# A change to a kernel

A Trainium2 kernel in raw Bass. Each change is traced through the code before it is run; then its result is given, and at the end why.

## The inputs

From the reference program:

~~~python
D_MODEL = 1024
BATCH = 1
SEQ = 256
DEPTH = 2
GRID_W = 64
CTX_LEN = 256
N_MOD = 6
NORM_EPS = 1e-6
NEG_INF = -1e30
ROPE_BASE = 10000.0
Q_BLOCK = 128
A_HEAD_DIM = 64
A_HEADS = D_MODEL // (2 * A_HEAD_DIM)
A_WIDTH = A_HEADS * A_HEAD_DIM
WIN_ROWS_MAX = 8
WIN_COLS = 16
B_WIDTH = D_MODEL // 2
B_CONV = 31
C_WIDTH = D_MODEL // 2
C_CONV = 3
D_QK_DIM = 64
D_V_DIM = 2 * D_QK_DIM
D_HEADS = D_MODEL // (4 * D_QK_DIM)
D_QK_COLS = D_HEADS * 2 * D_QK_DIM
D_WIDTH = D_HEADS * D_V_DIM
EVEN_IN = 3 * A_WIDTH + 2 * B_WIDTH
EVEN_OUT = A_WIDTH + B_WIDTH
ODD_IN = 3 * C_WIDTH + 2 * D_QK_COLS + D_WIDTH
ODD_OUT = C_WIDTH + D_WIDTH
N_GROUPS = 4
EXPERTS_PER_GROUP = 8
N_EXPERTS = N_GROUPS * EXPERTS_PER_GROUP
TOP_K = 2
D_EXPERT = D_MODEL // 4
N_EVEN = (DEPTH + 1) // 2
N_ODD = DEPTH // 2
kernel_name = "hybrid_natten_conformer_shortconv_diffattn_hmoe_dit"
_drawn_inputs = setup_inputs
def setup_inputs(seed: int = 0) -> dict:
    key = jax.random.key(seed)
    ks = iter(jax.random.split(key, 32))
    def nrm(shape, scale):
        return jax.random.normal(next(ks), shape, jnp.float32) * scale
    return {
        "x": nrm((BATCH, SEQ, D_MODEL), 1.0),
        "c": nrm((BATCH, D_MODEL), 1.0),
        "ctx": nrm((BATCH, CTX_LEN, D_MODEL), 1.0),
        "c_ctx": nrm((D_MODEL,), 1.0),
        "w_mod": nrm((DEPTH, D_MODEL, N_MOD * D_MODEL), D_MODEL ** -0.5),
        "b_mod": nrm((DEPTH, N_MOD * D_MODEL), 0.02),
        "norm_mix": 1.0 + nrm((DEPTH, D_MODEL), 0.05),
        "norm_ffn": 1.0 + nrm((DEPTH, D_MODEL), 0.05),
        "norm_final": 1.0 + nrm((D_MODEL,), 0.05),
        "even_w_in": nrm((N_EVEN, D_MODEL, EVEN_IN), D_MODEL ** -0.5),
        "even_w_out": nrm((N_EVEN, EVEN_OUT, D_MODEL), EVEN_OUT ** -0.5),
        "even_rpb": nrm((N_EVEN, A_HEADS, 2 * WIN_ROWS_MAX - 1, 2 * WIN_COLS - 1), 0.02),
        "even_dw": nrm((N_EVEN, B_CONV, B_WIDTH), B_CONV ** -0.5),
        "even_dw_b": nrm((N_EVEN, B_WIDTH), 0.01),
        "even_ln_g": 1.0 + nrm((N_EVEN, B_WIDTH), 0.05),
        "even_ln_b": nrm((N_EVEN, B_WIDTH), 0.01),
        "odd_w_in": nrm((N_ODD, D_MODEL, ODD_IN), D_MODEL ** -0.5),
        "odd_w_out": nrm((N_ODD, ODD_OUT, D_MODEL), ODD_OUT ** -0.5),
        "odd_conv": nrm((N_ODD, C_CONV, C_WIDTH), C_CONV ** -0.5),
        "odd_lambda": nrm((N_ODD, 4, D_QK_DIM), 0.1),
        "odd_subln": 1.0 + nrm((N_ODD, D_V_DIM), 0.05),
        "moe_wg": nrm((DEPTH, D_MODEL, N_GROUPS), D_MODEL ** -0.5),
        "moe_bg": nrm((DEPTH, N_GROUPS), 0.01),
        "moe_we": nrm((DEPTH, D_MODEL, N_EXPERTS), D_MODEL ** -0.5),
        "moe_be": nrm((DEPTH, N_EXPERTS), 0.01),
        "moe_w1": nrm((DEPTH, N_EXPERTS, D_MODEL, D_EXPERT), D_MODEL ** -0.5),
        "moe_w3": nrm((DEPTH, N_EXPERTS, D_MODEL, D_EXPERT), D_MODEL ** -0.5),
        "moe_w2": nrm((DEPTH, N_EXPERTS, D_EXPERT, D_MODEL), D_EXPERT ** -0.5),
    }
def setup_inputs(seed=0):
    import zlib
    import numpy as np
    out = dict(_drawn_inputs(seed))
    spreads = {}
    factors = {'even_rpb': 3.094, 'odd_subln': 2.754}
    for name, (base, spread) in spreads.items():
        noise = np.random.default_rng([zlib.crc32(name.encode()), seed]).standard_normal(out[name].shape)
        drawn = base * np.exp(spread * noise) if base else spread * noise
        out[name] = jnp.asarray(drawn.astype(out[name].dtype))
    for name, factor in factors.items():
        out[name] = (out[name] * factor).astype(out[name].dtype)
    return out
~~~

## The kernel

This version passes the check below. Parts that the changes do not touch are left out, as marked.

~~~python
from contextlib import ExitStack
import numpy as np
import concourse.bass as bass
from concourse import mybir
F32 = mybir.dt.float32
I32 = mybir.dt.int32
F16 = mybir.dt.float16
ALU = mybir.AluOpType
ACT = mybir.ActivationFunctionType
AX = mybir.AxisListType
P = 128
D = 1024
# ... lines 13 to 28 left out
EXPERTS = GROUPS * PER_GROUP
# ... lines 30 to 32 left out
PER_LOOP = 4
CAP = 64
# ... lines 35 to 37 left out
BANKS = 8
C_ID, C_SWAP, C_TRI, C_ONE, C_PLACE, C_IOTA, C_VAL, C_POW, C_OFF = 0, 128, 256, 384, 512, 544, 608, 624, 656
# ... lines 40 to 82 left out
def psum_plan():
    jobs, placed = [], {}
    def add(name, who, wide=1, bank=None):
# ... lines 86 to 88 left out
        for (t, h), bank in LATE_BANKS.items():
# ... lines 90 to 204 left out
    plan, drained, last_of_bank, at = {}, {"act": 0, "dve": 0}, {}, 0
    for n, (name, who, wide) in enumerate(jobs):
# ... lines 207 to 213 left out
        plan[name] = dict(n=n, bank=banks[0], wide=wide, full=n + 1, who=who, drained=drained[who],
# ... lines 215 to 225 left out
    for name, slots in (("mod01", 4), even[0], ("mod00", 4), *even[1:], ("mod", 4 * len(MOD_ORDER)), ("mod12", 4),
                        ("out0", 4), ("moe0", MOE_SLOTS[0]), ("in1", 6), ("mod15", 4), ("conv1", 6), ("out1", 4),
                        ("moe1", MOE_SLOTS[1])):
# ... lines 229 to 251 left out
def trunk(nc, A):
    plan = psum_plan()
    at = slots_before()
    ctx = ExitStack()
    with ctx:
        def sb(name, shape, dt=F32):
            return ctx.enter_context(nc.sbuf_tensor(name, shape, dt))
        def sem(name):
            return ctx.enter_context(nc.semaphore(name))
        X = sb("X", [P, 4, D])
        ring = sb("ring", [P, RING, SLOT])
        RH = sb("RH", [P, 4096])
        RT = sb("RT", [P, 4096])
# ... lines 265 to 274 left out
        RM = sb("RM", [P, 2288])
# ... lines 276 to 283 left out
        ps = ctx.enter_context(nc.psum_tensor("ps", [P, BANKS, 512], F32))
        ident = const[:, C_ID:C_ID + P]
        swap = const[:, C_SWAP:C_SWAP + P]
        ones = const[:, C_ONE:C_ONE + P]
        iota = const[:, C_IOTA:C_IOTA + CAP]
        H = RH[:, :].rearrange("p (t d) -> p t d", t=4)
# ... lines 290 to 305 left out
        DP = RAB[:, 2048:4096].rearrange("p (n k) -> p n k", n=4)
        Z = RM[:, :].rearrange("p (c s t) -> p c s t", c=4, s=2)
        SQ = RM[:, 0:2048].rearrange("p (c t) -> p c t", c=4)
        SG = PR
        SD = PR[:, 0, :]
        CU = RM[:, 0:4 * (SEQ + 2)].rearrange("p (c t) -> p c t", c=4)
        CC = RM[:, 1032:1032 + 1024].rearrange("p (c t) -> p c t", c=4)
# ... lines 313 to 318 left out
        spare = [RAB[:, 0:2048], RAB[:, 2048:4096], G[:, :, :].rearrange("p s d -> p (s d)"), BIASF[:, :],
                 mod_rows[:, :, :].rearrange("p v n -> p (v n)"), RM[:, 0:SLOT],
                 X[:, 2:4, :].rearrange("p t d -> p (t d)")]
        back = [RAB[:, 0:2048], RAB[:, 2048:4096], RH[:, 2048:4096], RM[:, 0:2048]]
        XG = RH[:, 0:2048].rearrange("p (b d) -> p b d", b=4)
        YS = RH[:, 2048:3072].rearrange("p (b d) -> p b d", b=2)
        XGX, YSX = RH[:, 3072:3584], RH[:, 3584:4096]
        XT = RT[:, 0:1024].rearrange("p (b j a s) -> p b j a s", b=2, j=4, a=2)
        XTX = RT[:, 1024:1536].rearrange("p (j a s) -> p j a s", j=4, a=2)
        SA = RT[0:CAP, 1536:2048].rearrange("p (b f) -> p b f", b=2)
        HID = RT[0:CAP, 2048:2560].rearrange("p (b f) -> p b f", b=2)
        SAX, HIDX = RT[0:CAP, 2560:2816], RT[0:CAP, 2816:3072]
        HT = RT[:, 3456:3968].rearrange("p (b f s) -> p b f s", b=4, f=2)
        HTX = RT[:, 3328:3456].rearrange("p (f s) -> p f s", f=2)
# ... lines 333 to 356 left out
        shift32 = RM[:, 2 * 572 + PAD:2 * 572 + PAD + 256].rearrange("p (c n) -> p c n", c=NCH)
        shift_rows = RM[:, 3 * 572 + PAD:3 * 572 + PAD + 256]
        first_shift = small[:, 208:212]
        sumsq_parts = small[:, 176:208].rearrange("p (l t b) -> p l t b", l=2, t=4)
        def temp(at, *shape):
            n = int(np.prod(shape))
            names = "abcd"[:len(shape)]
            return RM[:, at:at + n].rearrange(f"p ({' '.join(names)}) -> p {' '.join(names)}",
                                              **{k: v for k, v in zip(names, shape)})
        logits = temp(0, 4, GROUPS + EXPERTS)
        chosen = RM[:, 144:208].bitcast(F16).rearrange("p (t e) -> p t e", t=4)
# ... lines 368 to 374 left out
        gmax, least, gsum = [temp(1000 + 4 * i, 4) for i in range(3)]
        rank_of = temp(1020, 8)
        count = temp(1032, EXPERTS)
# ... lines 378 to 383 stand in the diff
        dve_drained = sem("dve_drained")
        landed = [sem(f"landed{i}") for i in range(RING)]
        ring_free = sem("ring_free")
# ... lines 387 to 415 left out
        h_stored = sem("h_stored")
        router_exp = sem("router_exp")
        router_max = sem("router_max")
# ... lines 419 to 424 stand in the diff
        scattered = [sem(f"scattered{i}") for i in range(2)]
        xT_full, xT_ready = sem("xT_full"), sem("xT_ready")
        up_full, gate_ready, hid_ready = sem("up_full"), sem("gate_ready"), sem("hid_ready")
# ... lines 428 to 448 left out
        tiles_of = {0: 4, 1: 2}
        tokens = [P * tiles_of[l] for l in (0, 1)]
# ... lines 451 to 455 left out
        xu_mix = [8, 8 + 8 + 4]
        xu_moe = [8 + 8, 8 + 8 + 4 + 4]
        def hT_drained(eng, k):
# ... lines 459 to 464 stand in the diff
            return ps[:, bank, :] if wide == 1 else ps[:, bank:bank + wide, :]
        def full(eng, *name):
            eng.wait_ge(psum_full, plan[name]["full"])
            return bank_of(name)
        def drained(eng, *name):
            job = plan[name]
            eng.wait_ge(act_drained if job["who"] == "act" else dve_drained, job["drained"])
# ... lines 472 to 475 left out
        def extra_counts(eng, l, i):
            word = eng.value_load(extra_i[0:1, l, i:i + 1] if isinstance(i, int) else
                                  extra_i[0:1, l, bass.ds(i, 1)], min_val=0, max_val=4095)
            return [(word >> (3 * q)) & 7 for q in range(PER_LOOP)]
        def load_result_gate(eng):
            for half in (0, 1):
                eng.dma_start(GY[CAP * half:CAP * (half + 1), :],
                              gate_row[1, 5][0:1, 512 * half:512 * (half + 1)].broadcast_to([CAP, 512])).then_inc(ld_gate[1, 5], 16)
        def load_gate(eng, l, v):
            streams = (LATENT, CONTEXT)[:2 - l]
            eng.wait_ge(gate_stored[l, v], 16 * len(streams))
            for s in streams:
                eng.dma_start(G[:, s, :], gate_row[l, v][s:s + 1, :].broadcast_to([P, D])).then_inc(ld_gate[l, v], 16)
# ... lines 489 to 508 left out
        def router_weights(eng, l):
# ... lines 510 to 515 left out
            eng.dma_start(RB[:, 0:GROUPS], A["moe_bg"][l:l + 1, :].broadcast_to([P, GROUPS])).then_inc(ld_router[l], 16)
            eng.dma_start(RB[:, GROUPS:], A["moe_be"][l:l + 1, :].broadcast_to([P, EXPERTS])).then_inc(ld_router[l], 16)
# ... lines 518 to 521 left out
            def step(ins, wait=True):
                count[0] += 1
                ins.then_inc(semaphore, 1)
                if wait:
                    eng.wait_ge(semaphore, count[0])
# ... lines 527 to 530 left out
        def _(sp):
# ... lines 532 to 558 left out
            def experts(l):
                base = at[f"moe{l}"]
                assert slots_filled[0] == base
                def weight(slot, landing, i, q, k):
                    e = i * PER_LOOP + q
                    one = slice(e, e + 1) if isinstance(e, int) else bass.ds(e, 1)
# ... lines 565 to 616 left out
                if l == 0:
                    sp.wait_ge(gathered[1], 16)
                    next_in_ring(2)
                else:
                    sp.wait_ge(h_stored, 16 * 6)
# ... lines 622 to 627 stand in the diff
                        in_ring(e // PER_LOOP, e % PER_LOOP, k)
                with sp.Fori(PEELED, LAST_GROUP) as i:
                    for q in range(PER_LOOP):
# ... lines 631 to 640 left out
                else:
                    sp.dma_start(GF, A["norm_final"].rearrange("(o d) -> o d", o=1).broadcast_to([P, D])).then_inc(ld_final, 16)
# ... lines 643 to 667 left out
            sp.dma_start(LAMROW, A["odd_lambda"].rearrange("o a b -> o (a b)").broadcast_to([P, 256])).then_inc(ld_lam, 16)
# ... lines 669 to 706 left out
        def _(pe):
# ... lines 708 to 739 left out
            def warm(name, n):
                for before in plan[name]["before"]:
                    drained(pe, *before)
                for _ in range(n):
                    pe.matmul(bank_of(name)[:, BLK:2 * BLK], ident, const[:, 0:BLK], start=True, stop=True)
# ... lines 745 to 796 left out
            def token_logits(l, t):
# ... lines 798 to 800 left out
                for p in (0, 64):
                    mm = pe.matmul(bank[:, 0:n], LT[:, t, :], ident[:, p:p + n], start=(p == 0), stop=(p == 64))
                close(mm)
            def tile_rows(l, t):
                for a in (0, 1):
                    bank = open_bank("h2", l, t, a)
                    for j in range(4):
                        mm = pe.transpose(bank[:, P * j:P * (j + 1)], hT[:, 4 * a + j, P * t:P * (t + 1)], ident)
# ... lines 809 to 817 left out
            def norm_and_logits(l, early, half):
# ... lines 819 to 831 left out
                if not early:
                    warm(("lgT", l, 0), 3)
# ... lines 834 to 837 left out
            def ranks(l):
                T = tiles_of[l]
                bank = open_bank("rank", l)
                pe.wait_ge(one_hot, l + 1)
                M, tri, every = chosen, zero_one[:, 0, :], zero_one[:, 1, :]
                for t in range(T):
# ... lines 844 to 848 left out
                for t in range(T):
                    mm = pe.matmul(bank[:, EXPERTS * 4:EXPERTS * 5], every, M[:, t, :],
                                   start=(t == 0), stop=(t == T - 1))
                close(mm)
            def slot_rows(l, part):
                T = tiles_of[l]
                n_blocks = T * P // CAP
                bank = open_bank("slots", l, part)
                def rows(out, at, v):
                    for n in range(2 * T):
                        for half in (0, 1):
                            mm = pe.matmul(out[CAP * half:CAP * (half + 1), :], at[:, n, :],
                                           rows_of[:, n, v, :].rearrange("p v e -> p (v e)"),
                                           start=(n == 0), stop=(n == 2 * T - 1))
# ... lines 863 to 868 left out
                for b in range(n_blocks):
                    pe.wait_ge(slot_hot, before + b + 2)
                    vs = slice(0, 2) if b else slice(1, 2)
                    out = bank[:, EXPERTS * (2 * b - 1):EXPERTS * (2 * b + 1)] if b else bank[:, 0:EXPERTS]
                    mm = rows(out, at_slot[:, (b + 1) % 2, :, :], vs)
# ... lines 874 to 879 stand in the diff
                n0, base = EXPERTS * l, at[f"moe{l}"]
                def emptied(bank):
                    names = list(plan)[:plan["slots", l, 1]["n"] + 1]
# ... lines 883 to 889 stand in the diff
                        mm = pe.transpose(ps[:, b, P * j:P * (j + 1)], XG[:, q % 4, j:512:4], ident)
                        if j == 0:
                            freed(mm)
                    mm.then_inc(xT_full, 1)
                def weight(i, q, k, wait=True):
                    if isinstance(i, int) and (PER_LOOP * i + q, k) in SPARE[l]:
# ... lines 896 to 903 left out
                def U(i, q, start=False):
                    n, b = i * PER_LOOP + (n0 + q), q % 2
# ... lines 906 to 909 left out
                    up(w, lambda c: XT[:, b, c % 4, c // 4, :], ps[:, 2 + b, :]).then_inc(up_full, 1)
                def up(w, xt, bank):
                    for c in range(NCH):
                        for k in (0, 1):
                            mm = pe.matmul(bank[CAP * k:CAP * (k + 1), 0:BLK], xt(c),
                                           w[k][:, BLK * c:BLK * (c + 1)], start=(c == 0), stop=(c == NCH - 1))
                    return mm
                def Hd(i, q):
                    n, b = i * PER_LOOP + (n0 + q), q % 2
                    pe.wait_ge(hid_ready, n + 1)
                    pe.sem_inc(pe_passed, 1)
                    for f in (0, 1):
                        mm = pe.transpose(ps[:, 4, 128 * b + CAP * f:128 * b + CAP * (f + 1)],
                                          HID[:, b, f:BLK:2], ident[0:CAP, 0:CAP])
# ... lines 924 to 926 left out
                def Dn(i, q):
                    n, b = i * PER_LOOP + (n0 + q), q % 2
                    pe.wait_ge(hidT_ready, n + 1)
                    w = weight(i, q, 2)
                    down(w, lambda f: HT[:, q % 4, f, :], ps[:, 5 + b, :]).then_inc(y_full, 1)
                def down(w, ht, bank):
                    for f in (0, 1):
                        for k in (0, 1):
                            mm = pe.matmul(bank[CAP * k:CAP * (k + 1), :], ht(f),
# ... lines 936 to 939 left out
                def more(i, q, count):
                    w = [weight(i, q, k, wait=False) for k in (0, 1)]
                    bank = ps[:, 7, :]
                    with pe.If(count > 0):
                        with pe.Fori(0, count):
# ... lines 945 to 948 left out
                            for j in range(4):
                                mm = pe.transpose(bank[:, P * j:P * (j + 1)], XGX[:, j:512:4], ident)
# ... lines 951 to 955 left out
                            for f in (0, 1):
                                mm = pe.transpose(bank[:, CAP * f:CAP * (f + 1)], HIDX[:, f:BLK:2],
                                                  ident[0:CAP, 0:CAP])
# ... lines 959 to 961 left out
                def used(i, q, ks):
                    free(sum(not isinstance(i, int) or (PER_LOOP * i + q, k) not in SPARE[l] for k in ks))
                def step(i, q, count, ahead=True):
                    if ahead:
                        T(*job_after(i, q, 1))
                    Hd(i, q - 1)
                    U(i, q)
                    if isinstance(i, int) and (i, q) == (LAST_GROUP, 1):
                        pe.wait_ge(late_ready, l + 1)
                    more(i, q, count)
                    used(i, q, (0, 1))
                    Dn(i, q - 1)
                    used(i, q - 1, (2,))
                def late_slots():
                    bank = ps[:, 7, :]
                    pe.wait_ge(x_y_ready, pe.snap(extras))
                    pe.wait_ge(late_hot_ready, l + 1)
                    for t in (0, 1):
                        for e in (0, 1):
                            at_bank = P * (2 * t + e)
                            mm = pe.transpose(bank[:, at_bank:at_bank + P], late_hot[:, t, e, :], ident)
                            freed(mm)
                    mm.then_inc(late_full, 1)
                def late_results():
                    banks = {(t, h): open_bank("late", l, t, h) for t, h in LATE_BANKS}
                    pe.wait_ge(late_ready, l + 1)
                    for t in LATE_TILES:
                        for e, expert in enumerate(LATE):
                            pe.wait_ge(y_ready, n0 + expert + 1)
                            for h in (0, 1):
                                p = slice(CAP * h, CAP * (h + 1))
                                mm = pe.matmul(banks[t, h], late_T[p, t, e, :], YS[p, expert % 2, :],
                                               start=(e == 0), stop=False)
                                freed(mm)
                        for h in (0, 1):
# ... lines 997 to 1009 stand in the diff
                more(0, 0, c[0])
                used(0, 0, (0, 1))
                for q in range(1, PER_LOOP):
# ... lines 1013 to 1030 left out
                pe.wait_ge(y_ready, n0 + EXPERTS)
# ... lines 1032 to 1036 left out
            warm(("u", 0, 0), 2)
            columns_of(0, 1)
            warm(("u", 0, 0), 2)
# ... lines 1040 to 1051 left out
            for name in plan["u", 0, 1]["before"]:
# ... lines 1053 to 1075 left out
            for ft in (0, 1):
                mm = pe.matmul(bank[:, 8 * ft:8 * ft + 8].rearrange("p (j s) -> p j s", j=4), shift_rows[:, P * ft:P * (ft + 1)],
                               ident.rearrange("p (j k) -> p j k", j=4)[:, :, 0:2], start=True, stop=True)
# ... lines 1079 to 1082 left out
            for c in range(4):
                mm = pe.transpose(bank[:, 40 * c:40 * c + 37], chan_rows[0:37, P * c:P * (c + 1)], ident[0:37, 0:37])
# ... lines 1085 to 1113 left out
            def probs_T(n):
                bank = open_bank("PT", n)
                pe.wait_ge(probs_ready, n + 1)
                for hh in (0, 1):
                    for kt in range(0 if n % 4 < 2 else 2, 4):
                        mm = pe.transpose(bank[:, hh, P * kt:P * (kt + 1)], PROBS[n % 3][:, hh, P * kt:P * (kt + 1)], ident)
# ... lines 1120 to 1182 left out
                mixed_half(1, h)
            transpose_tile(1, 3)
            transpose_tile(1, 2)
# ... lines 1186 to 1193 stand in the diff
                banks = [open_bank("xT", s, i) for i in range(4)]
                for t in (2 * s + 1, 2 * s):
                    pe.wait_ge(x_normed, h_before[2] + NORM_ORDER[2].index(t) + 1)
                    for i in range(4):
                        for r in (0, 1):
                            c, at_t = 2 * i + r, SEQ * r + P * (t % 2)
                            mm = pe.transpose(banks[i][:, at_t:at_t + P], H[:, t, P * c:P * (c + 1)], ident)
# ... lines 1201 to 1212 left out
            def diff_probs_T(n):
                bank = open_bank("DPT", n)
                pe.wait_ge(probs_ready, UNITS + n + 1)
                for kt in range(4):
                    mm = pe.transpose(bank[:, P * kt:P * (kt + 1)], DP[:, 2 * (n % 2), P * kt:P * (kt + 1)], ident)
# ... lines 1218 to 1228 left out
            def projected(what, b):
                w = slot(in1[what, b])
                tok = SEQ if what == "dq" else TOK
                for ft in (0, 1):
                    bank = open_bank(what, b, ft)
                    first = b == 0 and ft == 0
                    close(by_feature(bank[:, 0:tok], w, ft, hT[:, :, 0:tok],
                                     stream=(LATENT if what == "dq" else CONTEXT) if first else None))
# ... lines 1237 to 1252 left out
            warm(("xT", LATENT, 0), 10)
# ... lines 1254 to 1284 left out
            for t, h in banks:
                for before in plan["out", 1, t, h]["before"]:
                    drained(pe, *before)
                out_of(banks[t, h], CV, range(4), w, t, h)
            for g in (0, 1):
                bank = open_bank("DT", g)
                for n in range(4):
                    pe.wait_ge(o_scaled, 4 * g + n + 1)
                    mm = pe.transpose(bank[:, P * n:P * (n + 1)], OD[:, 4 * g + n, :], ident)
# ... lines 1294 to 1299 left out
                    free(2)
            for h in (0, 1):
                mixed_half(1, h)
            norm_and_logits(1, (), lambda h: mixed_half(0, h))
# ... lines 1304 to 1313 stand in the diff
            step = chained(act, act_step)
            def drain(out, bank, func=ACT.Copy, **kw):
                act.activation(out, bank, func, **kw).then_inc(act_drained, 1)
            for s, name in ((LATENT, "c"), (CONTEXT, "c_ctx")):
# ... lines 1318 to 1332 left out
            def first_norm_tile(t):
                act.wait_ge(ld_x if t < 2 else ld_ctx, 16)
                step(act.activation(H[:, t, :], X[:, t, :], ACT.Square, accum_out=sumsq[:, 0, t:t + 1]))
                act.activation(root[:, 0, t:t + 1], sumsq[:, 0, t:t + 1], ACT.Sqrt,
                               scale=1.0 / D, bias=eps).then_inc(norm_root, 1)
            def squares_of(l, t, h, after=False):
                T, part = tiles_of[l], sumsq_parts[:, l, t, :]
                k = 2 + 2 * l if after else 1 + 2 * l
                place = NORM_ORDER[k].index(t)
                act.wait_ge(x_updated, (xu_moe if after else xu_mix)[l] - 2 * T + 2 * place + h + 1)
                half = slice(512 * h, 512 * (h + 1))
                junk = back[t][:, D * h:D * h + 512] if after and t != 2 else H[:, t, half]
# ... lines 1345 to 1350 left out
            def combine_pair(l, first):
                units = [(t, h) for t in TILE_ORDER[tiles_of[l]][first:first + 2] for h in (0, 1)]
                if first:
# ... lines 1354 to 1385 left out
            def tile_rows(l, t):
                for a in (0, 1):
                    drain(H[:, t, 512 * a:512 * (a + 1)], full(act, "h2", l, t, a))
                drained(act, "h2", l, t, 1)
                act.dma_start(hrow[l][2 * P * t:2 * P * (t + 1), :].rearrange("(p r) d -> p (r d)", r=2),
                              H[:, t, :]).then_inc(h_stored, 16)
# ... lines 1392 to 1408 left out
            act.reg_mov(extras, 0)
            def experts(l):
                n0 = EXPERTS * l
# ... lines 1412 to 1418 stand in the diff
                    act.wait_ge(up_full, n + 1)
                    act.activation(SA[:, b, :], ps[0:CAP, 2 + b, 0:BLK], ACT.Silu).then_inc(gate_ready, 1)
                def copy_y(i, q):
                    n, b = i * PER_LOOP + (n0 + q), q % 2
                    act.wait_ge(y_full, n + 1)
                    act.wait_ge(scattered[b], (i * 2 + (n0 + q) // 2) * 16)
                    if isinstance(i, int) and PER_LOOP * i + q == 1:
                        act.wait_ge(late_zeroed, 32)
                    act.activation(YS[:, b, :], ps[:, 5 + b, :], ACT.Copy).then_inc(y_ready, 1)
                def late_slots():
                    act.wait_ge(late_full, l + 1)
                    act.activation(late_T.rearrange("p t e n -> p (t e n)"), ps[:, 7, :], ACT.Copy).then_inc(late_ready, 1)
                def more(q, count):
                    bank = ps[:, 7, :]
                    with act.If(count > 0):
                        with act.Fori(0, count):
# ... lines 1435 to 1437 left out
                            act.activation(XTX.rearrange("p j a s -> p (j a s)"), bank, ACT.Copy).then_inc(x_xT_ready, 1)
                            act.wait_ge(x_up_full, x)
                            act.activation(SAX, bank[0:CAP, 0:BLK], ACT.Silu).then_inc(x_gate_ready, 1)
                            if l == 0:
                                act.wait_ge(x_y_full, x)
                                act.activation(YSX, bank, ACT.Copy).then_inc(x_y_ready, 1)
                def one(i, q, count, ahead=True):
                    if ahead:
                        copy_xT(*job_after(i, q, 1))
                    silu(i, q)
# ... lines 1448 to 1453 stand in the diff
                act.wait_ge(extra_ready, l + 1)
                c = extra_counts(act, l, 0)
                more(0, c[0])
# ... lines 1457 to 1509 left out
            for what, b, _ in EVEN_BLOCKS[1:]:
# ... lines 1511 to 1514 left out
                for f in (0, 1):
# ... lines 1516 to 1524 left out
                    elif what == "q":
                        bank = full(act, what, b, f)
                        act.activation(rows_reversed(QK[:, 2 * b + f, 0:SEQ]), bank[:, 0:SEQ].rearrange("p (r t) -> p r t", t=GRID_W),
                                       ACT.Copy, scale=A_DIM ** -0.5)
# ... lines 1529 to 1586 left out
            def diff_exps(n):
                act.wait_ge(max_ready, UNITS + n + 1)
                for m in (0, 1):
                    drain(DP[:, 2 * (n % 2) + m, :], ps[:, plan["DS", n, m]["bank"], :], ACT.Exp,
# ... lines 1591 to 1633 left out
            for i, t in enumerate(TILE_ORDER[2]):
                for h in (0, 1):
                    half = slice(512 * h, 512 * (h + 1))
                    act.wait_ge(final_ready, 2 * i + h + 1)
                    act.dma_start(A["out"][0, P * t:P * (t + 1), half], H[:, t, half]).then_inc(stored, 16)
        @block.vector
        def _(dve):
# ... lines 1641 to 1659 left out
            def normed_tile(k, t):
                dve.wait_ge(norm_root, h_before[k] + NORM_ORDER[k].index(t) + 1)
                step(dve.reciprocal(rstd[:, k, t:t + 1], root[:, k, t:t + 1]))
                dve.tensor_scalar(H[:, t, :], X[:, t, :], rstd[:, k, t:t + 1], None, ALU.mult).then_inc(x_normed, 1)
# ... lines 1664 to 1685 left out
            def gated_half(l, t, h):
                i = 2 * NORM_ORDER[1 + 2 * l].index(t) + h
                before = xu_mix[l] - 2 * tiles_of[l]
# ... lines 1689 to 1700 left out
            def norm_and_logits(l, early):
# ... lines 1702 to 1707 left out
                rest = slice(1, tiles_of[l])
# ... lines 1709 to 1714 left out
            def group_choice(l, ts):
# ... lines 1716 to 1720 left out
                step(dve.tensor_tensor(rarg[:, ts, :], g, gmax[:, ts].unsqueeze(2).broadcast_to(of_group), ALU.subtract))
                step(dve.scalar_tensor_tensor(out=gc, in0=rarg[:, ts, :], scalar=0.0,
                                              in1=const[:, C_FALL:C_FALL + GROUPS].unsqueeze(1).broadcast_to(of_group),
                                              op0=ALU.is_ge, op1=ALU.mult))
                step(dve.tensor_reduce(least[:, ts], gc, AX.X, ALU.max))
                step(dve.tensor_tensor(gh, gc, least[:, ts].unsqueeze(2).broadcast_to(of_group), ALU.not_equal))
                step(dve.scalar_tensor_tensor(out=masked[:, ts, :].rearrange("p t (g e) -> p t g e", g=GROUPS),
                                              in0=gh.unsqueeze(3).broadcast_to([P, n, GROUPS, PER_GROUP]), scalar=NEG,
                                              in1=logits[:, ts, GROUPS:].rearrange("p t (g e) -> p t g e", g=GROUPS),
                                              op0=ALU.mult, op1=ALU.add))
            def group_choice_of(l, t):
# ... lines 1732 to 1738 left out
                step(dve.tensor_tensor(masked[:, t, :].rearrange("p (g e) -> p g e", g=GROUPS),
                                       ghot[:, t, :].unsqueeze(2).broadcast_to([P, GROUPS, PER_GROUP]),
                                       logits[:, t, GROUPS:].rearrange("p (g e) -> p g e", g=GROUPS), ALU.add))
                step(dve.tensor_scalar(rarg[:, t, :], g, gmax[:, t:t + 1], None, ALU.subtract), wait=False)
            def two_choices(ts):
                for t in range(ts.start, ts.stop):
# ... lines 1745 to 1750 left out
                    step(dve.tensor_tensor(choices[:, :, t, :], cand[:, t, :].unsqueeze(1).broadcast_to([P, 2, EXPERTS]),
                                           best_keys[:, t, 0:2].unsqueeze(2).broadcast_to([P, 2, EXPERTS]), ALU.is_equal))
            def route(l):
                T = tiles_of[l]
                group_choice_of(l, 0)
                two_choices(slice(0, 1))
                dve.tensor_tensor(chosen[:, 0:T, :], first_choice[:, 0:T, :], second_choice[:, 0:T, :],
                                  ALU.add).then_inc(one_hot, 1)
                dve.tensor_tensor(rarg[:, 4, 0:T], best[:, 0:T, 1], best[:, 0:T, 0], ALU.subtract).then_inc(router_max, 1)
                for k in (0, 1):
                    step(dve.tensor_tensor(rows_of[:, k * T:(k + 1) * T, :, :],
                                           choices[:, k, 0:T, :].unsqueeze(2).broadcast_to([P, T, 2, EXPERTS]),
# ... lines 1763 to 1768 stand in the diff
                done(dve.tensor_copy(count[0:1, :], bank[0:1, EXPERTS * 4:EXPERTS * 5]))
                step.sync()
                step(dve.tensor_reduce(rank_of[:, 0:2 * T].rearrange("p (k t) -> p k t", k=2), ranked[:, :, 0:T, :], AX.X, ALU.add))
                n_blocks = T * P // CAP
                hots = (0, NBLK + 1)[l]
                def hot(j):
# ... lines 1775 to 1777 left out
                    dve.scalar_tensor_tensor(
                        out=at_slot[:, j % 2, 0:2 * T, :],
                        in0=rank_of[:, 0:2 * T].unsqueeze(2).broadcast_to([P, 2 * T, CAP]), scalar=float(-CAP * b),
                        in1=(iota[:, ::-1] if j == 1 else iota).unsqueeze(1).broadcast_to([P, 2 * T, CAP]), op0=ALU.add,
                        op1=ALU.is_equal).then_inc(slot_hot, 1)
                hot(0)
                hot(1)
                bank = full(dve, "slots", l, 0)
# ... lines 1786 to 1791 left out
                drained(dve, "rank", l)
                step(dve.scalar_tensor_tensor(out=over, in0=count[0:1, :].unsqueeze(2).broadcast_to(every), scalar=1.0 / CAP,
                                              in1=iota[0:1, 1:n_blocks].unsqueeze(1).broadcast_to(every),
                                              op0=ALU.mult, op1=ALU.is_gt))
                step(dve.tensor_tensor(over, over, const[0:1, C_POW:C_POW + EXPERTS].unsqueeze(2).broadcast_to(every), ALU.mult))
                step(dve.tensor_reduce(words[0:1, :], over.rearrange("p (w q) b -> p w (q b)", q=PER_LOOP), AX.X, ALU.add))
                bank = full(dve, "slots", l, 1)
# ... lines 1799 to 1803 left out
                drained(dve, "slots", l, 1)
                dve.tensor_copy(extra_i[0:1, l, :], words[0:1, :]).then_inc(extra_ready, 1)
                dve.wait_ge(router_exp, l + 1)
                step(dve.tensor_reduce(gsum[:, 0:T], rexp[:, 0:T, :], AX.X, ALU.add))
                step(dve.scalar_tensor_tensor(out=gsum[:, 0:T], in0=rexp[:, 4, 0:T], scalar=1.0, in1=gsum[:, 0:T],
                                              op0=ALU.add, op1=ALU.mult))
                step(dve.reciprocal(topw[:, 0:T, 0], gsum[:, 0:T]))
                dve.wait_ge(extra_ready, l + 1)
                step(dve.tensor_tensor(topw[:, 0:T, 1], rexp[:, 4, 0:T], topw[:, 0:T, 0], ALU.mult))
                of_late, of_token = choices[:, :, 0:2, LATE[0]:EXPERTS], [P, 2, 2, 2]
                step(dve.tensor_tensor(late_by_choice[:, 0, :, :, :], of_late, topw[:, 0:2, :].rearrange("p t k -> p k t")
                                       .unsqueeze(3).broadcast_to(of_token), ALU.mult), wait=False)
                step(dve.tensor_tensor(late_by_choice[:, 1, :, :, :], of_late, rank_of[:, 0:2 * T]
                                       .rearrange("p (k t) -> p k t", k=2)[:, :, 0:2].unsqueeze(3).broadcast_to(of_token), ALU.mult))
# ... lines 1818 to 1820 left out
            def experts(l):
                n0 = EXPERTS * l
                def hidden(i, q):
                    n, b = i * PER_LOOP + (n0 + q), q % 2
                    dve.wait_ge(gate_ready, n + 1)
                    dve.tensor_tensor(HID[:, b, :], SA[:, b, :], ps[CAP:P, 2 + b, 0:BLK], ALU.mult).then_inc(hid_ready, 1)
                def copy_hT(i, q):
                    n, b = i * PER_LOOP + (n0 + q), q % 2
                    dve.wait_ge(hidT_full, n + 1)
                    dve.tensor_copy(HT[:, q % 4, :, ::-1], ps[:, 4, P * b:P * (b + 1)]
                                    .rearrange("p (f s) -> p f s", f=2)).then_inc(hidT_ready, 1)
                def more(q, count):
                    bank = ps[:, 7, :]
                    with dve.If(count > 0):
                        with dve.Fori(0, count):
# ... lines 1836 to 1838 left out
                            dve.tensor_tensor(HIDX, SAX, bank[CAP:P, 0:BLK], ALU.mult).then_inc(x_hid_ready, 1)
# ... lines 1840 to 1844 left out
                def gated_y(i, q):
                    n, b = i * PER_LOOP + (n0 + q), q % 2
                    dve.wait_ge(y_full, n + 1)
                    dve.wait_ge(scattered[b], (i * 2 + (n0 + q) // 2) * 16)
                    if isinstance(i, int) and PER_LOOP * i + q == 1:
                        dve.wait_ge(late_zeroed, 64)
                    dve.tensor_tensor(YS[:, b, :], ps[:, 5 + b, :], GY, ALU.mult).then_inc(y_ready, 1)
# ... lines 1852 to 2059 left out
            def diff_normalise(n):
# ... lines 2061 to 2063 left out
                k, first, second = 2 * (n % 4), DP[:, 2 * (n % 2), :], DP[:, 2 * (n % 2) + 1, :]
# ... lines 2065 to 2133 left out
        def _(pool):
# ... lines 2135 to 2138 left out
            pool.memset(RM[:, :], 0.0).then_inc(z_clear, 1)
# ... lines 2140 to 2155 left out
            def experts(l):
                n0 = EXPERTS * l
                pool.wait_ge(h_stored, 16 * (4 if l == 0 else 6))
                drained(pool, "slots", l, 0)
                def first_gather(q):
                    pool.indirect_dma_start(out=XG[:, q, :], out_offset=None, in_=hrow[l],
                                            in_offset=bass.IndirectOffsetOnAxis(ap=idx[:, 0, 0, q:q + 1], axis=0),
                                            bounds_check=2 * tokens[l] - 1, oob_is_err=False).then_inc(gathered[q], 16)
                def gather(i, q):
                    n = i * PER_LOOP + (n0 + q)
                    pool.wait_ge(xT_full, n - 3)
                    e = i * PER_LOOP + q
                    col = idx[:, 0, 0, e:e + 1] if isinstance(e, int) else idx[:, 0, 0, bass.ds(e, 1)]
# ... lines 2169 to 2171 left out
                    pool.indirect_dma_start(out=XG[:, q % 4, :], out_offset=None, in_=hrow[l],
                                            in_offset=bass.IndirectOffsetOnAxis(ap=GIDX[q % 4], axis=0),
                                            bounds_check=2 * tokens[l] - 1, oob_is_err=False).then_inc(gathered[q % 4], 16)
                def scatter(i, q):
                    n, b = i * PER_LOOP + (n0 + q), q % 2
                    pool.wait_ge(y_ready, n + 1)
                    e = i * PER_LOOP + q
                    col = idx[:, 0, 1, e:e + 1] if isinstance(e, int) else idx[:, 0, 1, bass.ds(e, 1)]
# ... lines 2180 to 2185 left out
                def late_zeros():
                    step(pool.memset(YS[:, 1, :], 0.0))
                    for e in LATE:
                        pool.indirect_dma_start(out=pair_out[l],
                                                out_offset=bass.IndirectOffsetOnAxis(ap=idx[:, 0, 1, e:e + 1], axis=0),
                                                in_=YS[:, 1, :], in_offset=None, bounds_check=4 * tokens[l] - 1,
                                                oob_is_err=False).then_inc(late_zeroed, 16)
# ... lines 2193 to 2225 left out
                def one(i, q, counts, first=False):
                    more(i, q, counts[q])
                    if q + 1 < PER_LOOP:
                        ahead(i, q + 1, counts[q + 1])
# ... lines 2230 to 2243 stand in the diff
                    counts = extra_counts(pool, l, i)
                    for q in range(PER_LOOP):
                        one(i, q, counts)
# ... lines 2247 to 2254 left out
                for b in (0, 1):
                    pool.wait_ge(scattered[b], 16 * ((n0 + EXPERTS) // 2 - 1))
# ... lines 2257 to 2295 left out
~~~

## The check

Each version is built for the chip and then run in the instruction-level simulator with its race detector on. The run must end, and the outputs must be finite and agree with the reference within bounds. A version can fail by a data race, a semaphore race, a deadlock, NaN or inf, wrong values, a read of memory that it has not written, or a refusal by the build. The simulator fills memory that was never written with NaN and refuses most reads of bytes that still belong to an earlier tile.

## Change 1, to the kernel above

~~~diff
--- before.py
+++ after.py
@@ -378,6 +378,8 @@
         words = temp(1128, EXPERTS // PER_LOOP)
         at_slot = RM[:, 1136:1648].bitcast(F16).rearrange("p (b n s) -> p b n s", b=2, n=8)
         LT = RM[:, 1648:2160].rearrange("p (t n) -> p t n", t=4)
+        first_key = RM[:, 1064:1068]
+        first_hot = RM[:, 1648:1904].rearrange("p (t s) -> p t s", t=4)
         rows_of = PR[:, 1, 0:256].bitcast(F16).rearrange("p (n v e) -> p n v e", n=8, v=2)
         psum_full = sem("psum_full")
         act_drained = sem("act_drained")
@@ -419,6 +421,7 @@
         one_hot = sem("one_hot")
         slot_hot = sem("slot_hot")
         slot_used = sem("slot_used")
+        first_hot_ready, first_full, first_ready = sem("first_hot_ready"), sem("first_full"), sem("first_ready")
         extra_ready, routed = sem("extra_ready"), sem("routed")
         gidx_ready, sidx_ready = sem("gidx_ready"), sem("sidx_ready")
         gathered = [sem(f"gathered{i}") for i in range(4)]
@@ -459,6 +462,7 @@
             last = NORM_ORDER[k][-1]
             drained(eng, "hT", k, last, 0)
             drained(eng, "hT", k, last, 1)
+        first_bank, turned_bank = [[(plan["slots", l, 1]["bank"] + k) % BANKS for l in (0, 1)] for k in (1, 2)]
         block = ctx.enter_context(nc.Block())
         def bank_of(name):
             bank, wide = plan[name]["bank"], plan[name]["wide"]
@@ -622,6 +626,7 @@
                     next_in_ring(1)
                     sp.wait_ge(gathered[1], 16 * (EXPERTS // PER_LOOP + 1))
                 sp.wait_ge(routed, l + 1)
+                sp.wait_ge(first_full, l + 1)
                 in_spare(5)
                 for e, k in ahead:
                     if e < PER_LOOP * PEELED and (e, k) != (PER_LOOP * PEELED - 1, 2):
@@ -874,6 +879,25 @@
                     if b < n_blocks - 2:
                         mm.then_inc(slot_used, 1)
                 close(mm)
+            def before_ranks(l, bank):
+                drained(pe, *[n for n in list(plan)[:plan["rank", l]["n"]] if plan[n]["bank"] == bank][-1])
+            def first_products(l):
+                bank = ps[:, first_bank[l], :]
+                before_ranks(l, first_bank[l])
+                drained(pe, "h2", l, 0, 1)
+                pe.wait_ge(first_hot_ready, l + 1)
+                T = tiles_of[l]
+                for t in range(T):
+                    for a in (0, 1):
+                        mm = pe.matmul(bank[CAP * a:CAP * (a + 1), :], first_hot[:, t, :], H[:, t, 512 * a:512 * (a + 1)],
+                                       start=(t == 0), stop=(t == T - 1))
+                mm.then_inc(first_full, 1)
+            def first_turned(l):
+                before_ranks(l, turned_bank[l])
+                pe.wait_ge(first_ready, l + 1)
+                for j in range(4):
+                    mm = pe.transpose(ps[:, turned_bank[l], P * j:P * (j + 1)], XG[:, 0, j:512:4], ident)
+                mm.then_inc(xT_full, 1)
             extras = pe.alloc_register("pe_extras")
             pe.reg_mov(extras, 0)
             def experts(l):
@@ -883,7 +907,7 @@
                     drained(pe, *[n for n in names if plan[n]["bank"] <= bank < plan[n]["bank"] + plan[n]["wide"]][-1])
                 def T(i, q, start=False):
                     n, b = i * PER_LOOP + (n0 + q), q % 2
-                    pe.wait_ge(gathered[q % 4], (i + ((n0 + q) // 4 + 1)) * 16)
+                    pe.wait_ge(gathered[q], (i + ((n0 + q) // 4 + 1 - (l + 1) * (q == 0))) * 16)
                     if not start:
                         pe.wait_ge(xT_ready, n - 1)
                     for j in range(4):
@@ -997,13 +1021,11 @@
                             pe.wait_ge(y_back[t][h], 16 * (l + 1))
                             close(pe.matmul(banks[t, h], first_weight[:, t, :], back[t][:, D * h:D * h + 512],
                                             start=False, stop=True))
-                emptied(0)
-                T(0, 0, start=(l == 0))
                 emptied(2)
                 U(0, 0, start=(l == 0))
                 emptied(1)
                 T(0, 1, start=(l == 0))
-                for bank in range(3, BANKS):
+                for bank in (0, 3, 4, 5, 6, 7):
                     emptied(bank)
                 pe.wait_ge(extra_ready, l + 1)
                 c = extra_counts(pe, l, 0)
@@ -1186,8 +1208,10 @@
             norm_and_logits(0, (3, 2), lambda h: mixed_half(0, h))
             warm(("rank", 0), 1)
             ranks(0)
-            warm(("slots", 0, 0), 3)
+            warm(("slots", 0, 0), 2)
+            first_products(0)
             slot_rows(0, 0)
+            first_turned(0)
             slot_rows(0, 1)
             experts(0)
             def stream_T(s):
@@ -1304,10 +1328,10 @@
             warm(("rank", 1), 4)
             ranks(1)
             warm(("slots", 1, 0), 1)
+            first_products(1)
             slot_rows(1, 0)
+            first_turned(1)
             slot_rows(1, 1)
-            drained(pe, "rank", 1)
-            warm(("rank", 1), 4)
             experts(1)
         @block.scalar
         def _(act):
@@ -1412,7 +1436,8 @@
                 def copy_xT(i, q):
                     n, b = i * PER_LOOP + (n0 + q), q % 2
                     act.wait_ge(xT_full, n + 1)
-                    act.activation(XT[:, b, :, :, :].rearrange("p j a s -> p (j a s)"), ps[:, b, :],
+                    bank = turned_bank[l] if isinstance(i, int) and (i, q) == (0, 0) else b
+                    act.activation(XT[:, b, :, :, :].rearrange("p j a s -> p (j a s)"), ps[:, bank, :],
                                    ACT.Copy).then_inc(xT_ready, 1)
                 def silu(i, q):
                     n, b = i * PER_LOOP + (n0 + q), q % 2
@@ -1448,6 +1473,8 @@
                     more(q, count)
                     if l == 0:
                         copy_y(i, q - 1)
+                act.wait_ge(first_full, l + 1)
+                act.activation(XG[:, 0, :], ps[:, first_bank[l], :], ACT.Copy).then_inc(first_ready, 1)
                 copy_xT(0, 0)
                 silu(0, 0)
                 copy_xT(0, 1)
@@ -1763,6 +1790,11 @@
                                            const[:, C_VAL + 8 * k:C_VAL + 8 * k + 2 * T].rearrange("p (t v) -> p t v", v=2)
                                            .unsqueeze(3).broadcast_to([P, T, 2, EXPERTS]), ALU.mult), wait=False)
                 bank = full(dve, "rank", l)
+                step(dve.scalar_tensor_tensor(out=first_key[:, 0:T], in0=chosen[:, 0:T, 0], scalar=-4096.0,
+                                              in1=bank[:, 0:EXPERTS * T:EXPERTS], op0=ALU.mult, op1=ALU.add))
+                dve.scalar_tensor_tensor(out=first_hot[:, 0:T, :], in0=first_key[:, 0:T].unsqueeze(2).broadcast_to([P, T, CAP]),
+                                         scalar=4096.0, in1=iota.unsqueeze(1).broadcast_to([P, T, CAP]),
+                                         op0=ALU.add, op1=ALU.is_equal).then_inc(first_hot_ready, 1)
                 step(dve.tensor_tensor(ranked[:, :, 0:T, :], choices[:, :, 0:T, :],
                                        bank[:, 0:EXPERTS * T].rearrange("p (t e) -> p t e", t=T).unsqueeze(1)
                                        .broadcast_to([P, 2, T, EXPERTS]), ALU.mult), wait=False)
@@ -2230,14 +2262,16 @@
                     else:
                         ahead(i + 1, 0, extra_counts(pool, l, i + 1)[0])
                     gather(i + 1, q)
-                    if not first:
+                    if first:
+                        late_zeros()
+                    else:
                         scatter(i, q - 1)
-                for q in range(PER_LOOP):
+                pool.wait_ge(first_full, l + 1)
+                for q in range(1, PER_LOOP):
                     first_gather(q)
                 pool.wait_ge(extra_ready, l + 1)
                 counts = extra_counts(pool, l, 0)
                 ahead(0, 0, counts[0])
-                late_zeros()
                 for q in range(PER_LOOP):
                     one(0, q, counts, first=(q == 0))
                 with pool.Fori(1, LAST_GROUP) as i:
~~~

### Trace

1. Hunks in order.
- Buffers: `first_key = RM[:, 1064:1068]`, `first_hot = RM[:, 1648:1904]` (4 x 64 fp32).
- Semaphores: `first_hot_ready`, `first_full`, `first_ready`.
- Banks: `first_bank`, `turned_bank` are the bank of `slots,l,1` plus 1 and plus 2, mod 8.
- SP: waits `first_full` before `in_spare(5)`.
- PE: adds `before_ranks`, `first_products`, `first_turned`; the `gathered` count in `T` changes; `T(0, 0)` goes and `emptied(0)` moves; calls and warm-ups change in both layers.
- ACT: `copy_xT(0, 0)` reads `turned_bank`; a new copy writes `XG[:, 0, :]`.
- DVE: two new instructions make the one-hot.
- Pool: waits `first_full`, gathers only q = 1..3, and runs `late_zeros` inside the first `one`.

2. Bytes of `first_hot` and `first_key`. `LT = RM[:, 1648:2160]` overlaps `first_hot`. LT is read by `token_logits` on PE; DVE writes `first_hot` after `full(dve, "rank", l)`, and the rank matmuls come later on PE, whose matmuls complete in program order. So the LT reads are over. `at_slot` ends at 1648, `count` occupies 1032 to 1064 and `words` starts at 1128. The definitions in lines 368 to 374 are left out, so an overlap of 1064:1068 with one of them cannot be excluded, and none is printed. The later overwrite by weights in `spare[5] = RM[:, 0:SLOT]` is held by `sp.wait_ge(first_full, l + 1)`.

3. Is the one-hot right? A chosen token gives `first_key = rank - 4096`; adding 4096 returns rank, and equality with `iota` places it. An unchosen token gives rank + 4096, above every slot. All these are small exact integers. `chosen` comes before the rank matmuls, through `one_hot`, so the read is ordered. The first instruction has one PSUM input, the second none; all operands start at partition 0. The step wait separates `first_key` from its reader.

4. Is the slot order that of the gather? `hot(0)` uses plain `iota`; `hot(1)` uses `iota[:, ::-1]` and feeds the b = 0 product with `vs = slice(1, 2)`. `copy_hT` writes `HT[:, q % 4, :, ::-1]`, so the scatter order is reversed after an unreversed input. `first_products` puts token half a of slot s at partition 64a + s, and `XT` is viewed as `j a s`, which agrees. Unfilled slots become zero, which stays finite through Silu and the products.

5. The products. Each half accumulates over t in one bank, with a start for partitions 0 to 63 and a start for 64 to 127. The Trainium skill's PSUM page has a start clear only the quadrants written, so these groups are independent. `drained(pe, "h2", l, 0, 1)` covers the ACT writes of H for earlier tiles too, if tile 0 is last; `group_choice_of(l, 0)` after `rest = slice(1, ...)` points that way. `before_ranks` matches only a job's first bank; whether a wide job is the last user is decided in lines left out.

6. Bank reuse. `first_bank` is read by the ACT copy, and PE waits `first_ready` before `first_turned`. `turned_bank` is read by `copy_xT(0, 0)`, which raises `xT_ready`. `U(0, 0)` must consume `XT[:, 0]`; its wait is among lines 906 to 909, left out. `emptied(0)` still precedes any T on bank 0: T(0, 2) comes in `step(0, 1)`, after the loop `(0, 3, 4, 5, 6, 7)`.

7. Counts. For q = 0 in layer 0, the first gather is i = 1: (1 + 0 + 1 - 1) x 16 = 16. At i = 7 it is 112, the seventh. In layer 1, i = 1, n0 // 4 = 8: (1 + 8 + 1 - 2) x 16 = 128, the eighth, following seven. i = 7 gives 224 = 14 x 16. For q = 1 nothing changes, so SP's `gathered[1]` wait keeps its value. `xT_full` still rises once per expert: `first_turned` supplies number 1, and in layer 1 number 33. `gather(1, 0)` waits `xT_full` >= 1 and 33, so it cannot overwrite the block that is being transposed.

8. Can it deadlock? PE waits `first_hot_ready`, raised by DVE right after rank. ACT waits `first_full`, then PE waits `first_ready`; ACT's `extra_ready` wait comes later. `slot_rows(l, 1)` follows on PE and releases the DVE words. Pool's `late_zeros` waits behind `gather(1, 0)`, needing only the first `xT_full`, and `more(0, 0)`. `copy_y(0, 1)` or `gated_y(0, 1)` needs late_zeroed 32 or 64 after PE's later `step(0, 2)`. No cycle shows.

9. Pool writes over H. `XG = RH[:, 0:2048]` is H tiles 0 and 1, and `YS[:, 1, :]` is in tile 2. Pool's gathers and memset follow both `pool.wait_ge(h_stored, 16 * (4 if l == 0 else 6))` and `first_full`. PE's reads and the stores of H are both finished there.

10. The ACT write over H. The added line `act.activation(XG[:, 0, :], ps[:, first_bank[l], :], ...)` writes RH[:, 0:512], which is `H[:, 0, 0:512]`. Who else uses those bytes? In `tile_rows(l, 0)`, ACT issues `act.dma_start(hrow[l][...], H[:, t, :]).then_inc(h_stored, 16)` with t = 0: a DMA that reads them. Does anything order its end before the copy? The copy's wait is `first_full`, raised by PE matmuls that waited for bank drains, `h2` drained (the ACT activations, not the DMA) and `first_hot_ready`. That last comes from DVE through rank, `one_hot` and the logits; no printed line of that chain waits on `h_stored`.

11. Could the shared ACT queue order them? The DMA is only issued from ACT; the DMA page of the Trainium skill says that the ordering an author has is the completion semaphore, so an instruction issued later on ACT may write while the transfer still reads. The printed waits on `h_stored` are Pool's and SP's (16 * 6, for layer 1), and ACT's copy waits on neither. Before the change the first writer of these bytes was Pool's `first_gather(0)`, behind `h_stored`; that wait still stands on Pool, but the new first writer, ACT's copy, is not behind it. Tile 0 looks like the last tile, so its store is the youngest. ACT's lines 1392 to 1408 and some of its main sequence are left out, so a wait there cannot be ruled out; `experts` on ACT as printed has none before the copy.

12. Remaining consequence: if the write beat the read, `hrow` would hold gathered rows in place of tokens. With routing time in between, the values may well come out right, but the accesses remain unordered in both layers.

13. Weighing. The one-hot, counts, slot order and SP guard close, and no cycle appears. The unordered pair is the store's read of `H[:, 0, 0:512]` and ACT's write of `XG[:, 0, :]`, met first in layer 0 and independent of schedule as an ordering gap. The forecast is a data race, with doubt left only by unseen ACT lines and the wide-bank question.

Verdict before the run: it fails with a data race (chance of passing: 25 in 100).

### Result

The version failed with a data race.

~~~text
RaceCondition: Single-core race (core 0)
WRITE(RH) without proper synchronization with prior op READ(RH) that updates h_stored to 64, but this WRITE only waited on h_stored >= 0. The prior op is SDMA packets on HWDGE queue of Activation (qActDynamicHW) engines 0,1,2,3,4,5,6,7,8,9,10,11,12,13,14,15 (#21 on engine 0).
Prior Instruction I-7510 : ACT DMACopy wait:S[act_drained]>=81 out=[dt.float32@hrow0_set:[[1024, 128], [1, 1024]]] in=[dt.float32@RH_set:[[4096, 128], [1, 1024]]] queue=qActDynamicHW mode=Copy oob_is_err=True cce_op=AluOpType.bypass single_packet=False ant_dge_precooked=True  update:S[h_stored]+=16
Current Instruction I-7517 : ACT Activation wait:S[first_full]>=1 out=[dt.float32@RH_set:[[4096, 128], [1, 512]]] in=[dt.float32@ps_set+3584:[[4096, 128], [1, 512]], 0, 1, 0] func=ActivationFunctionType.Copy  update:S[first_ready]++1
~~~

## Trying a fix

Steps 10 and 11 found it: I-7510 is the store of H[:, 0, :], which takes `h_stored` to 64, and I-7517 is ACT's copy into XG[:, 0, :], waiting only `first_full` >= 1. The copy needs 64 in layer 0 and 96 in layer 1.

~~~diff
--- before.py
+++ after.py
@@ -1474,4 +1474,5 @@
                     if l == 0:
                         copy_y(i, q - 1)
+                act.wait_ge(h_stored, 16 * (4 if l == 0 else 6))
                 act.wait_ge(first_full, l + 1)
                 act.activation(XG[:, 0, :], ps[:, first_bank[l], :], ACT.Copy).then_inc(first_ready, 1)
~~~

Four stores in layer 0 and two more in layer 1 give 64 and 96, so each wait covers every store's end. ACT issued them earlier and they need nothing later, so no cycle arises; layer 1's increments follow the first wait. The new bank drains, the place of `first_key` and Pool's left-out index lines remain unseen, and layer 1 has not been reached. Passing is likelier than not. Chance of passing: 74 in 100.

The patched version passed the check.

The run confirms that the store and the copy were the fault and that the waits for 64 and 96 deadlock in neither layer; the patched version was not run on a chip. The patch cures the fault. The shared count makes the copy wait for every tile's store, although only tile 0's reads its bytes, so that overlap is given up, and PE waits behind it for `first_ready`. The same wait in `first_products`, before `first_full` is raised, would order the pair too; that variant was not run.

## Why change 1 failed

The deciding rule is the Trainium skill's DMA page: a transfer has finished only at its full semaphore count, and issue from the same queue does not order a later instruction after it. In the starting kernel the first gather wrote these bytes, behind Pool's wait on `h_stored`. Nothing orders the two on a chip either, so `hrow` could receive gathered rows; how often is not run.

The trace in hindsight. The forecast was right. Steps 10 and 11 decided it. The recounts of step 7 hold: 16 and 112 in layer 0, 128 and 224 in layer 1, and `xT_full` 1 and 33.

The result settles step 11's doubt about left-out ACT lines for layer 0, and step 5's "if tile 0 is last" there, since the offset-free store brings the count to 64. Step 12's "in both layers" is not run for layer 1 without the wait. Steps 2, 5 and 6 rested partly on left-out lines; the patched version keeps `first_key` and `before_ranks`, and no fault was reported in it.

When a change moves the first overwrite of a buffer to a compute instruction of another engine, list the DMAs that still read those bytes and check that the new writer's wait chain shows them complete, as a wait on their completion semaphore at its full count does; having issued the DMA from the same engine does not count.
